# A change to a kernel

A Trainium2 kernel in Tile for eight cores. Each change is traced through the code before it is run; then its result is given, and at the end why.

## The inputs

From the reference program:

~~~python
D_MODEL = 2048
BATCH = 1
SEQ = 256
DEPTH = 2
N_META = 16
EPS = 1e-6
ATT_HEADS = 8
QK_NOPE = 128
QK_ROPE = 64
V_DIM = 128
Q_LORA = 512
KV_LORA = 256
ROPE_THETA = 10000.0
Q_BLOCK = 128
ATT_WIDTH = ATT_HEADS * V_DIM
SSM_GROUP = 16
SSM_WIDTH = D_MODEL - ATT_WIDTH
SSM_GROUPS = SSM_WIDTH // SSM_GROUP
SSM_STATE = 64
DT_MIN = 1e-3
DT_MAX = 1e-1
MIX_WIDTH = ATT_WIDTH + SSM_WIDTH
IN_COLS = Q_LORA + KV_LORA + QK_ROPE + SSM_WIDTH
D_FF = 5632
N_EXPERTS = 8
TOP_K = 2
D_FF_EXPERT = 1408
N_DENSE = (DEPTH + 1) // 2
N_MOE = DEPTH // 2
kernel_name = "hybrid_mla_s5_moe_encoder"
F32 = jnp.float32
~~~

The reference program's inputs, by name, type and shape, before any split over the cores:

~~~text
x: bfloat16 [1, 256, 2048]
meta_tokens: bfloat16 [16, 2048]
mix_norm: bfloat16 [2, 2048]
w_in: bfloat16 [2, 2048, 1856]
q_norm: bfloat16 [2, 512]
w_uq: bfloat16 [2, 512, 1536]
kv_norm: bfloat16 [2, 256]
w_ukv: bfloat16 [2, 256, 2048]
ssm_lambda_re: bfloat16 [2, 2, 64, 64]
ssm_lambda_im: bfloat16 [2, 2, 64, 64]
ssm_log_step: bfloat16 [2, 2, 64]
ssm_b_re: bfloat16 [2, 2, 64, 64, 16]
ssm_b_im: bfloat16 [2, 2, 64, 64, 16]
ssm_c_re: bfloat16 [2, 2, 64, 16, 64]
ssm_c_im: bfloat16 [2, 2, 64, 16, 64]
ssm_d: bfloat16 [2, 1024]
ssm_w_glu: bfloat16 [2, 1024, 1024]
attn_out_norm: bfloat16 [2, 1024]
ssm_out_norm: bfloat16 [2, 1024]
w_out: bfloat16 [2, 2048, 2048]
ffn_norm: bfloat16 [2, 2048]
dense_w_gate: bfloat16 [1, 2048, 5632]
dense_w_up: bfloat16 [1, 2048, 5632]
dense_w_down: bfloat16 [1, 5632, 2048]
moe_router: bfloat16 [1, 2048, 8]
moe_w_gate: bfloat16 [1, 8, 2048, 1408]
moe_w_up: bfloat16 [1, 8, 2048, 1408]
moe_w_down: bfloat16 [1, 8, 1408, 2048]
final_norm: bfloat16 [2048]
~~~

## The kernel

This version passes the check below. Parts that the changes do not touch are left out, as marked.

~~~python
import math
import numpy as np
from concourse import mybir
import concourse.bass as bass
F16 = mybir.dt.float16
BF = mybir.dt.bfloat16
F32 = mybir.dt.float32
U16 = mybir.dt.uint16
ALU = mybir.AluOpType
AF = mybir.ActivationFunctionType
AX = mybir.AxisListType
L = 272
META = 16
EPS = 1e-6
G8 = [list(range(8))]
R1, R2, R3, S, P = 0, 45056, 90112, 114688, 136960
MAGIC = 12582912.0
TWO_PI = 6.283185
def input_shard_spec():
    c8 = ("core_a", "core_b", "hbm")
    return {
        "w_uq": (None, None, c8),
# ... lines 23 to 43 left out
def _rope_consts():
    inv = 10000.0 ** (-np.arange(0, 64, 2, dtype=np.float64) / 64)
    ang = inv[:, None] * np.arange(L, dtype=np.float64)[None, :]
    c, s = np.cos(ang), np.sin(ang)
    cs = np.concatenate([c, c, s, s], 0)
    cd = np.concatenate([c, c, c, c], 0)
    sd = np.concatenate([s, s, s, s], 0)
    return cs, cd, sd
def kernel(tc, ins, outs):
    nc = tc.nc
    out = outs[0]
    V, A, PE, GP, SP = nc.vector, nc.scalar, nc.tensor, nc.gpsimd, nc.sync
# ... lines 56 to 62 left out
    NT = np.stack([nE, nE, nF, nF]).reshape(1, -1).repeat(128, 0)
    NM = np.stack([nE, nF]).reshape(1, -1).repeat(128, 0)
# ... lines 65 to 70 left out
    c4 = np.concatenate([(kk_[:, None] < kk_[None, :]).astype(np.float16), np.ones((128, 128), np.float16), np.tile(kk_[None, :].astype(np.float16), (128, 1))], 1)
# ... lines 72 to 75 left out
    rows = np.arange(832)
# ... lines 77 to 92 left out
    with tc.manual_schedule(engines={mybir.EngineType.SP, mybir.EngineType.PE, mybir.EngineType.DVE, mybir.EngineType.Activation, mybir.EngineType.Pool}), tc.sbuf_pool(name="main", bufs=1) as pool, tc.psum_pool(name="ps", bufs=8) as pp:
        cnt = [0]
        def T(off, shape, dt, name):
            cnt[0] += 1
            return pool.tile(list(shape), dt, offset=off, name=f"{name}_{cnt[0]}", tag=f"{name}_{cnt[0]}")
        def PS():
            cnt[0] += 1
            return pp.tile([128, 512], F32, name="ps", tag="ps")
        def mm(o, l, r, st, sp):
            PE.matmul(o, lhsT=l, rhs=r, start=st, stop=sp)
        def warm(n):
            if not n:
                return
            wps = PS()
            for _ in range(n):
                mm(wps[:, :], I16[:], I16[:].unsqueeze(1).to_broadcast([128, 4, 128]), True, True)
        def xchg(dst, src, repeat=None, rearrange=None):
            with tc.collective(replica_groups=G8, shared_outs=[dst], sems=1) as cc:
                (recv,) = cc.sems
                inc = cc.remote_dma_broadcast_einops(dst.bitcast(U16), src.bitcast(U16), remote_sem=recv, repeat=repeat, rearrange=rearrange)
                cc.wait_inc(recv, inc, acquire=[dst])
        class Multi:
            def __init__(self, dsts):
                self.cm = tc.collective(replica_groups=G8, shared_outs=dsts, sems=len(dsts))
                self.cc = self.cm.__enter__()
                self.sems = list(self.cc.sems)
            def send(self, dst, src, **kw):
                sem = self.sems.pop(0)
                inc = self.cc.remote_dma_broadcast_einops(dst.bitcast(U16), src.bitcast(U16), remote_sem=sem, **kw)
                self.cc.wait_inc(sem, inc, acquire=[dst])
                if not self.sems:
                    self.cm.__exit__(None, None, None)
        def xchgs(items):
            with tc.collective(replica_groups=G8, shared_outs=[d for d, *_ in items], sems=len(items)) as cc:
                incs = []
                for sem, (d, prep, kw) in zip(cc.sems, items):
                    srcap = prep()
                    incs.append(cc.remote_dma_broadcast_einops(d.bitcast(U16), srcap.bitcast(U16), remote_sem=sem, **kw))
                for sem, inc, (d, *_) in zip(cc.sems, incs, items):
                    cc.wait_inc(sem, inc, acquire=[d])
        gdump = nc.dram_tensor("gdump", [16, 4], F16, kind="Internal")
        gcnt = [0]
        def gate(t):
            g = gcnt[0]
            gcnt[0] += 1
            SP.dma_start(out=gdump[g:g + 1, 0:2], in_=t)
        pof = [P + 57184]
        def small(shape, dt, name):
            n = int(np.prod(shape[1:])) * (4 if dt == F32 else 2)
            t = T(pof[0], shape, dt, name)
            pof[0] += (n + 31) // 32 * 32
            assert pof[0] <= 196608 - 512
            return t
# ... lines 146 to 152 left out
        XS = R2 + 28672
# ... lines 154 to 162 left out
        A.dma_start(out=ldt[:], in_=ins["ssm_log_step"].rearrange("l d g -> (l d g)").unsqueeze(0).to_broadcast([128, 32]))
        A.dma_start(out=C2[:], in_=d_c2[:, :])
        A.dma_start(out=gb[:], in_=ins["mix_norm"][0].rearrange("(k p) -> k p", p=128))
        PH = C2[:, 0:4]
        NT4 = C2[:, 4:68].rearrange("p (tj d) -> p tj d", d=2)
        NM2 = C2[:, 68:100].rearrange("p (tj d) -> p tj d", d=2)
        RJ = C2[:, 100:135]
        SGN = C2[:, 135:136]
        HPI = C2[:, 136:137]
        MHALF = C2[:, 137:145]
        ident = C1[:, 0:128]
        CS = C1[:, 128:400]
        C3 = T(P + 1600, [128, 544], F32, "c3")
        COSD, SIND = C3[:, 0:272], C3[:, 272:544]
# ... lines 177 to 180 left out
        IBF = T(P + 4544, [128, 128], BF, "ibf")
# ... lines 182 to 186 left out
        H = T(P + 4800, [128, 2, L], F32, "h")
        smw = {}
        def load_win(l, part):
            w = smw.setdefault(l, {})
            if part == 0:
                w["win"] = T(S, [128, 16, 232], BF, "win")
            wi = ins["w_in"][l].rearrange("(k p) f -> p k f", p=128)
            for h in range(2):
                ks = slice(8 * h, 8 * h + 8)
                if part == 0:
                    SP.dma_start(out=w["win"][:, ks, 0:104], in_=wi[:, ks, bass.ds(pid * 104, 104)])
                else:
                    SP.dma_start(out=w["win"][:, ks, 104:232], in_=wi[:, ks, bass.ds(pid * 128 + 832, 128)])
# ... lines 200 to 212 left out
        def load_glu(l):
            w = smw[l]
            w["wglu"] = T(S + 15616, [128, 8, 128], BF, "wglu")
            SP.dma_start(out=w["wglu"][:], in_=ins["ssm_w_glu"][l].rearrange("(k p) f -> p k f", p=128))
            w["wout"] = T(S + 7424, [128, 16, 256], BF, "wout")
            for h in range(4):
                SP.dma_start(out=w["wout"][:, 4 * h:4 * h + 4, :], in_=ins["w_out"][l, 512 * h:512 * h + 512].rearrange("(k p) f -> p k f", p=128))
        rawb = T(P + 36832, [64, 2, 1024], BF, "rawb")
        rawc = T(R3 + 14848, [64, 16, 2, 64], BF, "rawc")
        def load_raw(i):
            nm = ("ssm_b_re", "ssm_b_im", "ssm_c_re", "ssm_c_im")[i]
            r = slice(32 * (i % 2), 32 * (i % 2) + 32)
            for dup in range(2):
                if i < 2:
                    SP.dma_start(out=rawb[r, dup, :], in_=ins[nm].rearrange("l d g a b -> (l d g) (a b)"))
                else:
                    SP.dma_start(out=rawc[r, :, dup, :], in_=ins[nm].rearrange("l d g a b -> (l d g) a b"))
        gsc = nc.dram_tensor("gsc", [2, 832], BF, kind="Internal")
# ... lines 231 to 242 left out
        def load_w0(k0, k1):
            for k in range(k0, k1):
                ksl = slice(128 * k, 128 * k + 128)
                SP.dma_start(out=W0[k // 8][:, k % 8, 0:704], in_=ins["dense_w_gate"][0, ksl, :])
                SP.dma_start(out=W0[k // 8][:, k % 8, 768:1408], in_=ins["dense_w_up"][0, ksl, 0:640])
        def load_w0_tail():
            for h in range(2):
                SP.dma_start(out=W0[h][:, :, 704:768], in_=ins["dense_w_up"][0, 1024 * h:1024 * h + 1024, 640:704].rearrange("(k p) f -> p k f", p=128))
        prm_b = small([128, 2, 8], BF, "prm_b")
        prm = small([128, 2, 8], F32, "prm")
# ... lines 253 to 256 left out
        def load_prm():
            for l in range(2):
                SP.dma_start(out=prm_b[0:104, l, 0:1], in_=gsc[l, bass.ds(pid * 104, 104)].unsqueeze(1))
        def load_prm2():
            for l in range(2):
                SP.dma_start(out=prm_b[:, l, 1:2], in_=ins["attn_out_norm"][l].unsqueeze(1))
                SP.dma_start(out=prm_b[:, l, 2:3], in_=ins["ssm_out_norm"][l].unsqueeze(1))
                SP.dma_start(out=prm_b[:, l, 3:5], in_=ins["ffn_norm"][l].rearrange("(k p) -> p k", p=128))
                SP.dma_start(out=prm_b[:, l, 5:7], in_=ins["mix_norm"][l, bass.ds(pid * 256, 256)].rearrange("(k p) -> p k", p=128))
                SP.dma_start(out=dtT[:, l, :], in_=ins["ssm_d"][l].rearrange("(g c) -> c g", c=16))
        onec = small([128, 4], BF, "onec")
# ... lines 268 to 280 left out
        def load_rest0():
            SP.dma_start(out=xo[0][0:16, :], in_=ins["meta_tokens"][:, bass.ds(pid * 256, 256)])
            SP.dma_start(out=xo[0][16:128, :], in_=ins["x"][0, 0:112, bass.ds(pid * 256, 256)])
            SP.dma_start(out=xo[1][:, :], in_=ins["x"][0, 112:240, bass.ds(pid * 256, 256)])
            SP.dma_start(out=xo[2][0:16, :], in_=ins["x"][0, 240:256, bass.ds(pid * 256, 256)])
            load_glu(0)
            SP.dma_start(out=wr[:], in_=ins["moe_router"][0, bass.ds(pid * 256, 256), :].rearrange("(k p) e -> p k e", p=128))
            SP.dma_start(out=e8[:], in_=d_e8[bass.ds(pid * 128, 128), :])
            load_prm2()
            load_w0(4, 16)
            load_w0_tail()
        lamT = small([128, 2, 32], F32, "lamT")
        RAW = T(R2 + 24576, [128, 4, 16, 32], F16, "RAW")
        dtv = small([128, 32], F32, "dtv")
        def ssm_lam():
            ps = PS()
            V.tensor_copy(lamt[:, :, 1, :], lamt[:, :, 0, :])
            for i in range(2):
                mm(ps[:, 32 * i:32 * i + 32], lamt[:, i].rearrange("r a b -> r (a b)"), IBF[0:32, 0:32], True, True)
            V.tensor_copy(lamT[:].rearrange("p a b -> p (a b)"), ps[:, 0:64])
            A.activation(out=dtv[:], in_=ldt[:], func=AF.Exp)
        def ssm_raw(i):
            for h in range(2):
                ps = PS()
                for c8 in range(8):
                    c = 8 * h + c8
                    if i == 0:
                        src = rawb[:].rearrange("r u (p c) -> r c (u p)", c=16)[:, c, :]
                    else:
                        src = rawc[:, c].rearrange("r u p -> r (u p)")
                    mm(ps[:, 64 * c8:64 * c8 + 64], src, IBF[0:64, 0:64], True, True)
                A.copy(RAW[:, 2 * i:2 * i + 2, 8 * h:8 * h + 8, :], ps[:].rearrange("p (c i r) -> p i c r", c=8, i=2))
        def build_ssm(l, B0, B):
            sl = slice(16 * l, 16 * l + 16)
            n = [0]
            def sm():
                n[0] += 64
                assert n[0] <= 1536
                return T(B0 + n[0] - 64, [128, 16], F32, "bs")
            def tt(o, a, b, op):
                V.tensor_tensor(out=o, in0=a, in1=b, op=op)
            def fl2(t):
                return t.rearrange("p a b -> p (a b)")
            ZA = B0 + 1536
# ... lines 325 to 329 left out
            def nfrac(o, a, t):
                V.tensor_scalar(out=t, in0=a, scalar1=MAGIC, scalar2=None, op0=ALU.add)
                V.scalar_tensor_tensor(out=o, in0=t, scalar=MAGIC, in1=a, op0=ALU.subtract, op1=ALU.subtract)
# ... lines 333 to 363 left out
            COS = T(P + 15776, [128, 16, 35], F32, "COS")
            SIN = T(P + 18016, [128, 16, 35], F32, "SIN")
# ... lines 366 to 379 left out
            SE = GP
            def st(o, a, b, op):
                SE.tensor_tensor(out=o, in0=a, in1=b, op=op)
# ... lines 383 to 396 left out
            def pterm(o, ta, xa):
                tt(o, tT[:, ta].unsqueeze(2).to_broadcast(sh), xa.unsqueeze(1).to_broadcast(sh), ALU.mult)
            EG = T(ZA, [128, 8, 16, 16], F16, "EG")
            tmpb = T(ZA + 4096, [128, 8, 16, 16], F16, "tmpb")
            ET = T(P + 22496, [128, 16, 128], F16, "ET") if l else T(R3 + 14848, [128, 16, 192], F16, "ET")
            Fm = T(P + 26592, [128, 8, 16, 16], F16, "Fm")
            F2 = T(P + 30688, [128, 128, 16], F16, "F2")
            M = T(P + 34784, [128, 8, 128], F16, "M")
# ... lines 405 to 444 left out
            KC = T(ZA, [128, 8, 240], F16, "KC")
# ... lines 446 to 481 left out
            yield
        def rs_tok(ms_src, n, name, eps=False):
            r = T(misc(n * 4), [128, n], F32, name)
            if eps:
                V.tensor_scalar(out=r[:], in0=ms_src, scalar1=EPS, scalar2=None, op0=ALU.add)
                ms_src = r[:]
            GP.tensor_tensor(out=r[:], in0=ms_src, in1=MHALF[:, 0:n], op=ALU.pow)
            return r
        mof = [0]
        def misc(nbytes):
            nb = (nbytes + 31) // 32 * 32
            if mof[0] + nb > 1024:
                mof[0] = 0
            o = P + 50688 + mof[0]
            mof[0] += nb
            return o
        def rows_of(dst, cols, tts, doff, scale=None):
            ps = PS()
            w = tts[-1][1] - tts[0][0]
            for j, (a, b) in enumerate(tts):
                a0 = a - tts[0][0]
                mm(ps[:, a0:a0 + b - a], cols[0:b - a, j:j + 1].to_broadcast([b - a, 128]), ident[0:b - a, 0:b - a], True, True)
            A.copy(dst, ps[:, 0:w])
            return ps
        def part_ss(sqs, col, tts, base):
            ps = PS()
            for j, (a, b) in enumerate(tts):
                for i, s in enumerate(sqs):
                    mm(ps[:, j:j + 1], s[:, a - base:a - base + 128], col, i == 0, i == len(sqs) - 1)
            return ps
        T0 = [(0, 128), (128, 256), (256, 272)]
# ... lines 513 to 516 left out
        B = {}
        bgen = build_ssm(0, R3, B)
        next(bgen)
        XT = T(P + 6976, [128, 16, L], BF, "xt0")
# ... lines 521 to 525 left out
        def xtr(k0, k1):
            for k in range(k0, k1):
                ps = PS()
                for j, (a, b) in enumerate(T0):
                    mm(ps[:, a:b], xt[j][0:b - a, 128 * k:128 * k + 128], IBF[0:b - a, 0:b - a], True, True)
                if k % 2 == 0:
                    V.tensor_copy(XT[:, k, :], ps[:, 0:L])
                else:
                    A.copy(XT[:, k, :], ps[:, 0:L])
# ... lines 535 to 539 left out
        def ssq(j):
            a, b = T0[j]
            if j == 2:
                A.activation(out=junk[:, 0:256], in_=xq[:], func=AF.Square, scale=2048.0 ** -0.5, accum_out=sq8[:])
                return
            A.activation(out=junk[0:b - a, :], in_=xt[j][0:b - a, :], func=AF.Square, scale=2048.0 ** -0.5, accum_out=ss0[0:b - a, j:j + 1])
        def wfold(h):
            ks = slice(8 * h, 8 * h + 8)
            gbc = lambda n: gm0[:, ks].unsqueeze(2).to_broadcast([128, 8, n])
            GP.tensor_tensor(out=wg32[:, ks], in0=win0[:, ks, 0:104], in1=gbc(104), op=ALU.mult)
            GP.tensor_copy(whi[:, ks], wg32[:, ks])
        def ufold(h):
            ks = slice(8 * h, 8 * h + 8)
            gbc = lambda n: gm0[:, ks].unsqueeze(2).to_broadcast([128, 8, n])
            GP.tensor_tensor(out=wu0[:, ks], in0=win0[:, ks, 104:232], in1=gbc(128), op=ALU.mult)
        def wfold2(h):
            ks = slice(8 * h, 8 * h + 8)
            V.tensor_tensor(out=wlo[:, ks], in0=wg32[:, ks], in1=whi[:, ks], op=ALU.subtract)
        ssq(0)
        ssq(1)
        ssq(2)
        V.tensor_reduce(out=sel8[:], in_=ident.rearrange("p (t c) -> p t c", c=8), axis=AX.X, op=ALU.add)
        ps = PS()
        mm(ps[:, 0:16], gb[:], IBF[0:16, 0:16], True, True)
# ... lines 564 to 569 left out
        ps = PS()
        mm(ps[0:16, 0:1], sel8[:], sq8[:], True, True)
        V.tensor_copy(ss0[0:16, 2:3], ps[0:16, 0:1])
        warm(4)
        rh0t = rs_tok(ss0[:], 3, "rh0", True)
        wfold2(0)
        wfold2(1)
        ufold(0)
        ufold(1)
        def prep0():
            V.tensor_copy(mkb[0:104, :], mkf[0:104, :])
            V.tensor_copy(prm[:, :, 0:1], prm_b[:, :, 0:1])
        def own_h():
            for m in range(2):
                ps = PS()
                for j, (a, b) in enumerate(T0):
                    mm(ps[:, a:b], xo[j][0:b - a, 128 * m:128 * m + 128], IBF[0:b - a, 0:b - a], True, True)
                A.copy(H[:, m, :], ps[:, 0:L])
        def send_A(l, gcol, q0, tts, hsq):
            w = L - q0
            n3 = len(tts)
            mA = T(P + 56064, [128, 2 * w + 2 * n3], F16, "mA")
            if n3 == 3:
                GP.memset(hsq[:, :, L:384], 0.0)
            for g in range(2):
                V.tensor_scalar(out=mA[:, g * w:(g + 1) * w], in0=H[:, g, q0:L], scalar1=prm[:, l, gcol + g:gcol + g + 1], scalar2=None, op0=ALU.mult)
            for g in range(2):
                A.activation(out=hsq[:, g, 0:w], in_=H[:, g, q0:L], func=AF.Square)
            ps = part_ss([hsq[:, 0], hsq[:, 1]], onec[:, 0:1], tts, q0)
            mv = mA[:, 2 * w:].bitcast(F32)
            V.tensor_scalar(out=mv, in0=ps[:, 0:n3], scalar1=EPS / 8, scalar2=None, op0=ALU.add)
            XG = T(P + 6976, [128, 8, 2 * w + 2 * n3], F16, "XG")
            xchg(XG[:], mA[:], repeat="R p f -> S p R f")
            warm(10)
            ms = T(misc(12), [128, n3], F32, "msA")
            V.tensor_reduce(out=ms[:], in_=XG[:, :, 2 * w:].bitcast(F32).rearrange("p r c -> p c r"), axis=AX.X, op=ALU.add)
            r = rs_tok(ms[:], n3, "rA")
            return XG, r
        def mixer(l, get_x, rh, B, TA, W, loads, hooks):
            hk = lambda nm: hooks.get(nm, lambda: None)()
            q0 = 0 if l == 0 else META
            nq = L - q0
            tq = T0 if l == 0 else T1
            n3 = len(tq)
            XO = P + 6976
            nh = 1 if l else 2
            CW = nh * L
            psc, psu = PS(), PS()
            cws = [lambda k: W["win"][:, k, 0:104]] if l else [lambda k: whi[:, k, :], lambda k: wlo[:, k, :]]
            uw = (lambda k: W["win"][:, k, 104:232]) if l else (lambda k: wu0[:, k, :])
            Rh = T(TA + 22272, [128, L], F32, "Rh")
            for k in range(16):
                mm(psc[0:104, 0:L], cws[0](k), get_x(k), k == 0, l == 1 and k == 15)
            rows_of(Rh[:], rh(), T0, TA + 19104)
            hk("rows")
            for cw in cws[1:]:
                for k in range(16):
                    mm(psc[0:104, 0:L], cw(k), get_x(k), False, k == 15)
            for k in range(8):
                mm(psu[:, 0:L], uw(k), get_x(k), k == 0, False)
            sq = T(TA + 14208, [128, 384], BF, "sqc")
            GP.memset(sq[:, L:], 0.0)
            if l:
                mC = T(P + 51712, [128, CW + 12], F16, "mC")
                GP.memset(mC[:], 0.0)
            else:
                mC = mC0
            c32 = T(TA + 13120, [128, L], F32, "c32")
            V.tensor_tensor(out=c32[0:104, :], in0=psc[0:104, 0:L], in1=Rh[0:104, :], op=ALU.mult)
            A.activation(out=sq[0:104, 0:L], in_=c32[0:104, :], func=AF.Square)
            if l:
                V.tensor_scalar(out=mC[0:104, 0:L], in0=c32[0:104, :], scalar1=prm[0:104, l, 0:1], scalar2=None, op0=ALU.mult)
            else:
                cg = T(TA + 20640, [128, L], F32, "cg")
                V.tensor_scalar(out=cg[0:104, :], in0=c32[0:104, :], scalar1=prm[0:104, l, 0:1], scalar2=None, op0=ALU.mult)
                V.tensor_copy(mC[0:104, 0:L], cg[0:104, :])
                V.tensor_tensor(out=mC[0:104, L:2 * L], in0=cg[0:104, :], in1=mC[0:104, 0:L], op=ALU.subtract)
            ps = PS()
            for j, (a, b) in enumerate(T0):
                mm(ps[:, j:j + 1], sq[0:104, a:a + 128], mkb[0:104, 1:2], True, True)
            for j, (a, b) in enumerate(tq):
                mm(ps[:, 3 + j:4 + j], sq[0:104, a:a + 128], mkb[0:104, 0:1], True, True)
            mv = mC[:, CW:].bitcast(F32)
            V.tensor_scalar(out=mv[:, 0:3 + n3], in0=ps[:, 0:3 + n3], scalar1=EPS / 8, scalar2=None, op0=ALU.add)
            CG = T(P + 36832, [128, 8, L + 12], F16, "CG") if l else T(R2 + 28672, [128, 8, CW + 12], F16, "CG")
            xchg(CG[:], mC[:], repeat="R p f -> S p R f")
            loads(0, CG[0:1, 0, 0:2])
            for k in range(8, 16):
                mm(psu[:, 0:L], uw(k), get_x(k), False, k == 15)
            hk("postC")
            def ssm():
                u16 = T(TA, [128, L], F16, "u16")
                V.tensor_tensor(out=u16[:], in0=psu[:, 0:L], in1=Rh[:], op=ALU.mult)
                ut = T(TA + 544, [34, 8, 8, 16], F16, "ut")
                for hf in range(2):
                    ps = PS()
                    for t in range(4):
                        mm(ps[0:34, 128 * t:128 * t + 128], u16[:, 4 * hf + t::8], I16[:], True, True)
                    dst = ut[:, :, 4 * hf:4 * hf + 4, :].rearrange("k g t c -> k t g c")
                    srcp = ps[0:34, :].rearrange("k (t g c) -> k t g c", t=4, g=8)
                    if hf == 0:
                        V.tensor_copy(dst, srcp)
                    else:
                        A.copy(dst, srcp)
                U = T(TA + 2592, [128, 8, 34], F16, "U")
                ps = PS()
# ... lines 676 to 682 left out
                Hs = T(TA + 10912, [128, 16, 35], F16, "Hs")
                fl = lambda t: t.rearrange("p a b -> p (a b)")
                GP.memset(v[:, :, 0:1], 0.0)
                for d in range(2):
# ... lines 687 to 709 left out
                for hf in range(2):
                    ps = PS()
                    for j in range(4):
                        g = 4 * hf + j
                        o = ps[0:34, 128 * j:128 * j + 128]
                        for d in range(2):
                            mm(o, Hc[:, 8 * d + g, 0:34], B["F"][:, :, 8 * d + g], d == 0, False)
                            mm(o, Hs[:, 8 * d + g, 0:34], B["F2"][:, :, 8 * d + g], False, False)
                        mm(o, U[:, g, :], B["M"][:, g, :], False, True)
                    dst = ysb[:, :, 4 * hf:4 * hf + 4, :].rearrange("k t g c -> k g t c")
                    srcp = ps[0:34, :].rearrange("k (g t c) -> k g t c", t=8, g=4)
                    if hf == 0:
                        V.tensor_copy(dst, srcp)
                    else:
                        A.copy(dst, srcp)
                psy = PS()
                for t in range(8):
                    mm(psy[:, t:L:8], ysb[:, t].rearrange("k g c -> k (g c)"), I16[0:34, 0:34], True, True)
                y = psy[:, q0:L]
                w1 = T(TA + 3136, [128, nq], F32, "w1")
                w2 = T(TA + 4224, [128, nq], F32, "w2")
                g2 = T(TA + 12032, [128, nq], F32, "g2")
                A.activation(out=w1[:], in_=y, func=AF.Square)
                V.tensor_scalar(out=w1[:], in0=w1[:], scalar1=0.044715, scalar2=1.0, op0=ALU.mult, op1=ALU.add)
                V.tensor_tensor(out=w1[:], in0=w1[:], in1=y, op=ALU.mult)
                A.activation(out=w2[:], in_=w1[:], func=AF.Tanh, scale=math.sqrt(2.0 / math.pi))
                mG = T(P + 52288, [128, nq], F16, "mG")
                V.scalar_tensor_tensor(out=mG[:], in0=w2[:], scalar=1.0, in1=y, op0=ALU.add, op1=ALU.mult)
                V.scalar_tensor_tensor(out=g2[:], in0=w2[:], scalar=1.0, in1=y, op0=ALU.add, op1=ALU.mult)
                GG = T(P + 41376, [128, 8, nq], F16, "GG")
                OG = T(S if l else P + 36832, [128, 8, nq + 2 * n3], F16, "OG")
                SG = T(P + 45728, [128, 8, nq + 2 * n3], F16, "SG")
                mx_ = Multi([GG[:], OG[:], SG[:]])
                mxs.append((mx_, OG, SG))
                mx_.send(GG[:], mG[:], repeat="R p f -> S p R f")
                loads(1, GG[0:1, 0, 0:2])
                yield (g2, GG)
            def att():
                V.tensor_scalar(out=W["wq"][:, :, 192:224], in0=W["wq"][:, :, 160:192], scalar1=-1.0, scalar2=None, op0=ALU.mult)
                V.tensor_copy(W["wq"][:, :, 224:256], W["wq"][:, :, 128:160])
                if l == 0:
                    V.tensor_copy(selb[:], self_[:])
                msc = T(misc(24), [128, 3 + n3], F32, "msc")
                V.tensor_reduce(out=msc[:], in_=CG[:, :, CW:CW + 6 + 2 * n3].bitcast(F32).rearrange("p r c -> p c r"), axis=AX.X, op=ALU.add)
                rc = rs_tok(msc[:], 3 + n3, "rc")
                rkv = rc[:, 0:3]
                yield
                Rk = T(TA + 15840, [128, L], F32, "Rk")
                rows_of(Rk[:], rkv, T0, TA + 19104)
                yield
                qn = T(XO, [128, nq], F32, "qn")
# ... lines 761 to 764 left out
                for h in range(nh):
                    hs = slice(h * L, h * L + L)
                    for s in range(4):
                        mm(psk[:, 0:L], W["wkv"][:, s, 0:128], CG[:, 4 + s, hs], s + h == 0, s == 3 and h == nh - 1)
                    mm(pa[:, 0:L], selb[:, 0:128], CG[:, 7, hs], h == 0, h == nh - 1)
                    mm(pb[:, 0:L], selb[:, 128:256], CG[:, 7, hs], h == 0, h == nh - 1)
# ... lines 771 to 796 left out
                PT = T(XO + 6752, [128, 3, nq], F16, "PT")
# ... lines 798 to 868 left out
            if l:
                OG = next(ga)
# ... lines 871 to 873 left out
            if not l:
                OG = next(ga)
            def glu():
# ... lines 877 to 882 left out
                if n3 == 3:
                    GP.memset(sq3[:, nq:], 0.0)
                A.activation(out=sq3[:, 0:nq], in_=g2[:], func=AF.Square, scale=0.25)
                V.tensor_scalar(out=mS[:, 0:nq], in0=g2[:], scalar1=prm[:, l, 2:3], scalar2=0.25, op0=ALU.mult, op1=ALU.mult)
                ps = part_ss([sq3[:]], onec[:, 1:2], tq, q0)
                mv = mS[:, nq:].bitcast(F32)
                V.tensor_scalar(out=mv, in0=ps[:, 0:n3], scalar1=EPS / 8, scalar2=None, op0=ALU.add)
                mx_, OG, SG = mxs[0]
                mx_.send(SG[:], mS[:], repeat="R p f -> S p R f")
                return SG
            SG = glu()
            def omm(pw, buf, kb0, m):
                for k in range(8):
                    mm(pw[m][:, 0:nq], W["wout"][:, kb0 + k, 128 * m:128 * m + 128], buf[:, k, 0:nq], k == 0, k == 7)
            def oadd(pw, R, m):
                t = T(TA + 3136 + 1088 * m, [128, nq], F32, "wo")
                V.tensor_tensor(out=t[:], in0=pw[m][:, 0:nq], in1=R[:], op=ALU.mult)
                V.tensor_tensor(out=H[:, m, q0:L], in0=H[:, m, q0:L], in1=t[:], op=ALU.add)
            po, pz = [PS(), PS()], [PS(), PS()]
            def orow_r(buf):
                ms = T(misc(12), [128, n3], F32, "ms")
                V.tensor_reduce(out=ms[:], in_=buf[:, :, nq:].bitcast(F32).rearrange("p r c -> p c r"), axis=AX.X, op=ALU.add)
                return rs_tok(ms[:], n3, "rs")
            def orow_R(r, ro):
                R = T(ro, [128, nq], F32, "R")
                rows_of(R[:], r[:], tq, TA + 19104)
                return R
            rO = orow_r(OG)
            omm(po, OG, 0, 0)
            omm(po, OG, 0, 1)
            RO = orow_R(rO, TA + 16928)
            rS = orow_r(SG)
            omm(pz, SG, 8, 0)
            RS = orow_R(rS, TA + 18016)
            oadd(po, RO, 0)
            oadd(po, RO, 1)
            omm(pz, SG, 8, 1)
            oadd(pz, RS, 0)
            oadd(pz, RS, 1)
        def glu_hid(pg, pu, R, R05, n, hid_out, i, base, rows=128):
            a = T(base, [128, n], F32, "ga")
            b = T(base + 1088, [128, n], F32, "gb")
            t = T(base + 2176 + 1088 * (i % 2), [128, n], F32, "gt")
            V.tensor_tensor(out=a[0:rows], in0=pg, in1=R[0:rows], op=ALU.mult)
            V.tensor_tensor(out=b[0:rows], in0=pu, in1=R05[0:rows], op=ALU.mult)
            A.activation(out=t[0:rows], in_=a[0:rows], func=AF.Tanh, scale=0.5)
            V.scalar_tensor_tensor(out=t[0:rows], in0=t[0:rows], scalar=1.0, in1=a[0:rows], op0=ALU.add, op1=ALU.mult)
            V.tensor_tensor(out=hid_out, in0=t[0:rows], in1=b[0:rows], op=ALU.mult)
        def loads0(step, t):
            if step == 0:
                gate(t)
                load_rest0()
        def rows0():
            prep0()
            next(bgen)
            next(bgen)
        def postC0():
            ssm_raw(0)
        def postU0():
            ssm_raw(1)
            next(bgen)
            next(bgen)
        def nx():
            next(bgen)
        def nxx():
            next(bgen)
            next(bgen)
        def nx2():
            next(bgen)
            next(bgen)
            warm(4)
            next(bgen)
        def att1():
            for _ in bgen:
                pass
            A.activation(out=sq8[:], in_=sq8[:], func=AF.Exp)
            V.tensor_copy(prm[:, :, 1:8], prm_b[:, :, 1:8])
            own_h()
        mixer(0, lambda k: XT[:, k, :], lambda: rh0t[:], B, R2, smw[0], loads0, {"rows": rows0, "postC": postC0, "postU": postU0, "att0": nx2, "att0b": nx, "rot": nxx, "att1b": nx, "att1": att1})
        hsq = T(R2 + 5312, [128, 2, 384], BF, "hsq")
        XG, rA = send_A(0, 3, 0, T0, hsq)
        gate(XG[0:1, 0, 0:2])
        DD = T(R3, [128, 6, 2048], BF, "DD")
        for k in range(6):
            n = 128 if k < 5 else 64
            if n == 64:
                GP.memset(DD[64:128, k, :], 0.0)
            SP.dma_start(out=DD[0:n, k, :], in_=ins["dense_w_down"][0, 128 * k:128 * k + n, :])
# ... lines 971 to 974 left out
        MG = [T(R2 + 22528 * i, [128, 8, 1408], BF, "MG") for i in range(2)]
        MU = [T(R1 + 22528 * i, [128, 8, 1408], BF, "MU") for i in range(2)]
        def load_moe(t, nm, k0, k1):
            for k in range(k0, k1):
                SP.dma_start(out=t[k // 8][:, k % 8, :], in_=ins[nm][0, 0, 128 * k:128 * k + 128, :])
        B1 = {}
        bgen = build_ssm(1, R2 + 28672, B1)
        RF = T(P + 49024, [128, L], F32, "RF")
        load_moe(MG, "moe_w_gate", 0, 8)
        hid = T(P + 45728, [128, 6, L], F16, "hid0")
        GP.memset(hid[64:128, 5, :], 0.0)
        wsel = lambda k: (W0[k // 8], k % 8)
        xk = lambda k: XG[:, k // 2, (k % 2) * L:(k % 2 + 1) * L]
        for f in range(5):
            pg, pu = PS(), PS()
            for o, w in ((pg, 0), (pu, 768)):
                for k in range(16):
                    t, kk = wsel(k)
                    mm(o[:, 0:L], t[:, kk, w + 128 * f:w + 128 * f + 128], xk(k), k == 0, k == 15)
                if f == 0 and w == 0:
                    rows_of(RF[:], rA[:], T0, P + 36832)
                    for _ in range(3):
                        next(bgen)
            glu_hid(pg[:, 0:L], pu[:, 0:L], RF, RF, L, hid[:, f, :], f, P + 51712)
            next(bgen)
            if f == 1:
                next(bgen)
        pg = PS()
        for k in range(16):
            t, kk = wsel(k)
            mm(pg[:, 0:L], t[:, kk, 640:768], xk(k), k == 0, k == 15)
        glu_hid(pg[0:64, 0:L], pg[64:128, 0:L], RF, RF, L, hid[0:64, 5, :], 5, P + 51712, rows=64)
        src = [T(P + 6976 + 4352 * g, [128, 8, L], F16, "a2s") for g in range(2)]
        dst = [T(P + 36832 + 4352 * g, [128, 8, L], F16, "a2d") for g in range(2)]
        for m in [2 * i for i in range(8)] + [2 * i + 1 for i in range(8)]:
            ps = PS()
            for k in range(6):
                mm(ps[:, 0:L], DD[:, k, 128 * m:128 * m + 128], hid[:, k, :], k == 0, k == 5)
            if (m // 2) % 2 == 0:
                V.tensor_scalar(out=src[m % 2][:, m // 2, :], in0=ps[:, 0:L], scalar1=0.5, scalar2=None, op0=ALU.mult)
            else:
                A.activation(out=src[m % 2][:, m // 2, :], in_=ps[:, 0:L], func=AF.Copy, scale=0.5)
            if m == 2:
                for _ in bgen:
                    pass
                load_moe(MG, "moe_w_gate", 8, 12)
            if m >= 14:
                xchg(dst[m % 2][:], src[m % 2][:], rearrange="R p S f -> S p R f")
        for m in range(2):
            ps = PS()
            for r in range(8):
                mm(ps[:, 0:L], I16[:], dst[m][:, r, :], r == 0, r == 7)
            V.tensor_tensor(out=H[:, m, :], in0=H[:, m, :], in1=ps[:, 0:L], op=ALU.add)
        NQ = 256
        hsq = T(R3 + 5312, [128, 2, 384], BF, "hsq")
        XG1, rA1 = send_A(1, 5, 0, T0, hsq)
        gate(XG1[0:1, 0, 0:2])
        load_moe(MG, "moe_w_gate", 12, 16)
        def loads1(step, t):
            gate(t)
            if step == 0:
                load_moe(MU, "moe_w_up", 0, 16)
        mixer(1, lambda k: XG1[:, k // 2, (k % 2) * L:(k % 2 + 1) * L], lambda: rA1[:], B1, R3, smw[1], loads1, {})
        MD1 = T(R3, [128, 6, 2048], BF, "MD1")
        MD2 = T(S, [128, 5, 2048], BF, "MD2")
        C4 = T(P + 1600, [128, 384], F16, "c4")
        SP.dma_start(out=C4[:], in_=d_c4[:, :])
        TRI, ON16, IOTA = C4[:, 0:128], C4[:, 128:256], C4[:, 256:384]
        V.tensor_tensor(out=wrg[:], in0=wr[:], in1=prm[:, 1, 3:5].unsqueeze(2).to_broadcast([128, 2, 8]), op=ALU.mult)
        hg = T(P + 56064, [128, 2, NQ], F16, "hg")
        for g in range(2):
            V.tensor_scalar(out=hg[:, g, :], in0=H[:, g, META:L], scalar1=prm[:, 1, 3 + g:4 + g], scalar2=None, op0=ALU.mult)
        hsq = T(R3 + 23360, [128, 2, NQ], BF, "hsq")
        for g in range(2):
            A.activation(out=hsq[:, g, :], in_=H[:, g, META:L], func=AF.Square)
        pst, psl = [PS(), PS()], PS()
        for j in range(2):
            for g in range(2):
                mm(psl[:, 9 * j:9 * j + 8], H[:, g, META + 128 * j:META + 128 * j + 128], wrg[:, g, :], g == 0, g == 1)
        for j in range(2):
            for g in range(2):
                mm(pst[j][:, 128 * g:128 * g + 128], hg[:, g, 128 * j:128 * j + 128], I16[:], True, True)
            for g in range(2):
                mm(psl[:, 9 * j + 8:9 * j + 9], hsq[:, g, 128 * j:128 * j + 128], onec[:, 0:1], g == 0, g == 1)
        mL = T(P + 52736, [128, 36], F16, "mL")
        V.tensor_copy(mL[:].bitcast(F32), psl[:, 0:18])
        XL = T(P + 52832, [128, 8, 36], F16, "XL")
# ... lines 1062 to 1065 left out
        def prep_x():
            A.copy(mT[:, 0:256], pst[0][:, 0:256])
            V.tensor_copy(mT[:, 256:512], pst[1][:, 0:256])
            return mT[:]
        def prep_r():
            V.tensor_copy(rsrc[:].rearrange("p s g t -> p g s t"), H[:, :, META:L].rearrange("p g (s t) -> p g s t", s=8))
            return rsrc[:]
# ... lines 1073 to 1084 left out
        QS = T(P + 54912, [128, 128], F32, "QS")
        GP.tensor_tensor(out=qs1[:], in0=ident[:, 0:32], in1=ident[:, 32:64], op=ALU.add)
        GP.tensor_tensor(out=qs1[:], in0=qs1[:], in1=ident[:, 64:96], op=ALU.add)
        GP.tensor_tensor(out=qs1[:], in0=qs1[:], in1=ident[:, 96:128], op=ALU.add)
        GP.tensor_copy(QS[:].rearrange("p (q t) -> p q t", q=4), qs1[:].unsqueeze(1).to_broadcast([128, 4, 32]))
        qo = [P + 27392]
        def Q(shape, dt, name):
            n = int(np.prod(shape[1:])) * (2 if dt in (F16, BF) else 4)
            t = T(qo[0], shape, dt, name)
            qo[0] += (n + 31) // 32 * 32
            assert qo[0] <= P + 28640
            return t
        lgm = Q([128, 2, 9], F32, "lgm")
        V.tensor_reduce(out=lgm[:].rearrange("p j c -> p (j c)"), in_=XL[:].bitcast(F32).rearrange("p r c -> p c r"), axis=AX.X, op=ALU.add)
# ... lines 1099 to 1102 left out
        V.tensor_tensor(out=lo8[:], in0=lgm[:, :, 0:8], in1=e8[:].unsqueeze(1).to_broadcast([128, 2, 8]), op=ALU.mult)
        lo = Q([128, 2], F32, "lo")
        V.tensor_reduce(out=lo[:], in_=lo8[:], axis=AX.X, op=ALU.add)
        mask = Q([128, 2], F32, "mask")
        V.tensor_tensor(out=mask[:], in0=lo[:], in1=m8[:, :, 1], op=ALU.is_ge)
# ... lines 1108 to 1117 left out
        V.tensor_tensor(out=mr[:], in0=mask[:], in1=rr[:], op=ALU.mult)
        pos = Q([128, 4], F32, "pos")
        V.tensor_copy(pos[:, 0:3], psp[:, 0:3])
        ST = T(P + 19872, [128, 2, 128], F16, "ST")
        SG_ = T(P + 20896, [128, 2, 128], F16, "SGt")
        S2 = T(P + 20384, [128, 2, 128], F16, "S2")
        XA = T(P + 45728, [128, 16, 128], F16, "XA")
        hid = T(P + 24576, [128, 11, 128], F16, "hid1")
        Y = T(P + 15776, [128, 2048], F16, "Y")
        src = T(P + 28640, [128, 8, 16, 32], F16, "a2s")
        dst = T(P + 36832, [128, 8, 16, 32], F16, "a2d")
# ... lines 1129 to 1133 left out
        V.tensor_tensor(out=ga[:, :, 0], in0=m8[:, :, 1], in1=m8[:, :, 0], op=ALU.subtract)
        V.tensor_tensor(out=ga[:, :, 1], in0=lo[:], in1=m8[:, :, 0], op=ALU.subtract)
        V.tensor_tensor(out=ga[:], in0=ga[:], in1=rr[:].unsqueeze(2).to_broadcast([128, 2, 2]), op=ALU.mult)
        A.activation(out=ga[:], in_=ga[:], func=AF.Exp)
        go = Q([128, 2], F32, "go")
        V.tensor_scalar(out=go[:], in0=ga[:, :, 0], scalar1=2.0, scalar2=2.0, op0=ALU.mult, op1=ALU.add)
        V.reciprocal(out=go[:], in_=go[:])
        V.tensor_tensor(out=go[:], in0=go[:], in1=ga[:, :, 1], op=ALU.mult)
        V.tensor_tensor(out=go[:], in0=go[:], in1=mask[:], op=ALU.mult)
        def moe_gather():
            for q in range(4):
                ps = PS()
                for i in range(4):
                    k = 4 * q + i
                    for j in range(2):
                        mm(ps[:, 128 * i:128 * i + 128], XT2[:, k // 2, 256 * j + 128 * (k % 2):256 * j + 128 * (k % 2) + 128], ST[:, j, :], j == 0, j == 1)
                o = XA[:, 4 * q:4 * q + 4, :].rearrange("p a b -> p (a b)")
                if q % 2 == 0:
                    V.tensor_copy(o, ps[:])
                else:
                    A.copy(o, ps[:])
        def moe_s2():
            for j in range(2):
                V.tensor_scalar(out=SG_[:, j, :], in0=IOTA, scalar1=pos[:, j:j + 1], scalar2=go[:, j:j + 1], op0=ALU.is_equal, op1=ALU.mult)
            ps = PS()
            for j in range(2):
                mm(ps[:, 128 * j:128 * j + 128], SG_[:, j, :], I16[:], True, True)
            A.copy(S2[:].rearrange("p j t -> p (j t)"), ps[:, 0:256])
# ... lines 1162 to 1174 left out
            def scatter(q):
                for m in range(4 * q, 4 * q + 4):
                    ps = PS()
                    mm(ps[:, 0:256], Y[:, 128 * m:128 * m + 128], S2[:].rearrange("p j t -> p (j t)"), True, True)
                    o = src[:, :, 4 * (m % 4) + m // 4, :]
                    i_ = ps[:, 0:256].rearrange("p (s t) -> p s t", s=8)
                    if not first:
                        V.tensor_tensor(out=o, in0=o, in1=i_, op=ALU.add)
                    elif m % 2 == 0:
                        V.tensor_copy(o, i_)
                    else:
                        A.copy(o, i_)
# ... lines 1187 to 1225 left out
        V.tensor_scalar(out=msf[:], in0=psn[:, 0:1], scalar1=EPS, scalar2=None, op0=ALU.add)
        rf = rs_tok(msf[:], 1, "rf")
        ov = out[0].rearrange("(r t) (q f) -> q t r f", r=8, q=4)
        FG = [T(P + 6976 + 4096 * h, [128, 8, 256], BF, "FG") for h in range(2)]
        mF = [T(P + 19072 + 512 * h, [128, 256], BF, "mF") for h in range(2)]
        def prep_f(h):
            V.scalar_tensor_tensor(out=mF[h][:], in0=pso[h][:, 0:256], scalar=rf[:, 0:1], in1=gft[:, 256 * h:256 * h + 256], op0=ALU.mult, op1=ALU.mult)
            return mF[h][:]
# ... lines 1234 to 1238 left out
~~~

## The check

Each version is built for the chip and then run in the instruction-level simulator with its race detector on. The run must end, and the outputs must be finite and agree with the reference within bounds. A version can fail by a data race, a semaphore race, a deadlock, NaN or inf, wrong values, a read of memory that it has not written, or a refusal by the build. The simulator fills memory that was never written with NaN and refuses most reads of bytes that still belong to an earlier tile. Tile gives a tile its slot at its first write; tiles of one tag take their slots in the order in which the code first writes them, while other ready work may be reordered; a deadlock over slots is found when the kernel is built.

## Change 1, to the kernel above

~~~diff
--- before.py
+++ after.py
@@ -585,26 +585,26 @@
                 for j, (a, b) in enumerate(T0):
                     mm(ps[:, a:b], xo[j][0:b - a, 128 * m:128 * m + 128], IBF[0:b - a, 0:b - a], True, True)
                 A.copy(H[:, m, :], ps[:, 0:L])
-        def send_A(l, gcol, q0, tts, hsq):
-            w = L - q0
-            n3 = len(tts)
-            mA = T(P + 56064, [128, 2 * w + 2 * n3], F16, "mA")
-            if n3 == 3:
-                GP.memset(hsq[:, :, L:384], 0.0)
+        def send_A(l, gcol, hsq, pre, mx, XGs, fill):
+            mA = [T(P + 56064 + 544 * g, [128, L + 6 * g], F16, "mA") for g in range(2)]
+            GP.memset(hsq[:, :, L:384], 0.0)
             for g in range(2):
-                V.tensor_scalar(out=mA[:, g * w:(g + 1) * w], in0=H[:, g, q0:L], scalar1=prm[:, l, gcol + g:gcol + g + 1], scalar2=None, op0=ALU.mult)
-            for g in range(2):
-                A.activation(out=hsq[:, g, 0:w], in_=H[:, g, q0:L], func=AF.Square)
-            ps = part_ss([hsq[:, 0], hsq[:, 1]], onec[:, 0:1], tts, q0)
-            mv = mA[:, 2 * w:].bitcast(F32)
-            V.tensor_scalar(out=mv, in0=ps[:, 0:n3], scalar1=EPS / 8, scalar2=None, op0=ALU.add)
-            XG = T(P + 6976, [128, 8, 2 * w + 2 * n3], F16, "XG")
-            xchg(XG[:], mA[:], repeat="R p f -> S p R f")
-            warm(10)
-            ms = T(misc(12), [128, n3], F32, "msA")
-            V.tensor_reduce(out=ms[:], in_=XG[:, :, 2 * w:].bitcast(F32).rearrange("p r c -> p c r"), axis=AX.X, op=ALU.add)
-            r = rs_tok(ms[:], n3, "rA")
-            return XG, r
+                pre(g)
+                V.tensor_scalar(out=mA[g][:, 0:L], in0=H[:, g, :], scalar1=prm[:, l, gcol + g:gcol + g + 1], scalar2=None, op0=ALU.mult)
+                A.activation(out=hsq[:, g, 0:L], in_=H[:, g, :], func=AF.Square)
+                if g == 0:
+                    mx.send(XGs[0][:], mA[0][:], repeat="R p f -> S p R f")
+            ps = part_ss([hsq[:, 0], hsq[:, 1]], onec[:, 0:1], T0, 0)
+            V.tensor_scalar(out=mA[1][:, L:].bitcast(F32), in0=ps[:, 0:3], scalar1=EPS / 8, scalar2=None, op0=ALU.add)
+            mx.send(XGs[1][:], mA[1][:], repeat="R p f -> S p R f")
+            warm(fill)
+        def recv_A(XGs):
+            ms = T(misc(12), [128, 3], F32, "msA")
+            V.tensor_reduce(out=ms[:], in_=XGs[1][:, :, L:].bitcast(F32).rearrange("p r c -> p c r"), axis=AX.X, op=ALU.add)
+            return rs_tok(ms[:], 3, "rA")
+        def a_tiles():
+            return [T(P + 6976 + 4352 * g, [128, 8, L + 6 * g], F16, "XG") for g in range(2)]
+        KE = [2 * i for i in range(8)] + [2 * i + 1 for i in range(8)]
         def mixer(l, get_x, rh, B, TA, W, loads, hooks):
             hk = lambda nm: hooks.get(nm, lambda: None)()
             q0 = 0 if l == 0 else META
@@ -618,14 +618,18 @@
             cws = [lambda k: W["win"][:, k, 0:104]] if l else [lambda k: whi[:, k, :], lambda k: wlo[:, k, :]]
             uw = (lambda k: W["win"][:, k, 104:232]) if l else (lambda k: wu0[:, k, :])
             Rh = T(TA + 22272, [128, L], F32, "Rh")
-            for k in range(16):
-                mm(psc[0:104, 0:L], cws[0](k), get_x(k), k == 0, l == 1 and k == 15)
+            KO = KE if l else list(range(16))
+            for i, k in enumerate(KO):
+                if l and i == 8:
+                    for i_, k_ in enumerate(KO[:8]):
+                        mm(psu[:, 0:L], uw(k_), get_x(k_), i_ == 0, False)
+                mm(psc[0:104, 0:L], cws[0](k), get_x(k), i == 0, l == 1 and i == 15)
             rows_of(Rh[:], rh(), T0, TA + 19104)
             hk("rows")
             for cw in cws[1:]:
                 for k in range(16):
                     mm(psc[0:104, 0:L], cw(k), get_x(k), False, k == 15)
-            for k in range(8):
+            for k in range(0 if l else 8):
                 mm(psu[:, 0:L], uw(k), get_x(k), k == 0, False)
             sq = T(TA + 14208, [128, 384], BF, "sqc")
             GP.memset(sq[:, L:], 0.0)
@@ -654,7 +658,7 @@
             CG = T(P + 36832, [128, 8, L + 12], F16, "CG") if l else T(R2 + 28672, [128, 8, CW + 12], F16, "CG")
             xchg(CG[:], mC[:], repeat="R p f -> S p R f")
             loads(0, CG[0:1, 0, 0:2])
-            for k in range(8, 16):
+            for k in KO[8:]:
                 mm(psu[:, 0:L], uw(k), get_x(k), False, k == 15)
             hk("postC")
             def ssm():
@@ -730,9 +734,8 @@
                 w2 = T(TA + 4224, [128, nq], F32, "w2")
                 g2 = T(TA + 12032, [128, nq], F32, "g2")
                 A.activation(out=w1[:], in_=y, func=AF.Square)
-                V.tensor_scalar(out=w1[:], in0=w1[:], scalar1=0.044715, scalar2=1.0, op0=ALU.mult, op1=ALU.add)
-                V.tensor_tensor(out=w1[:], in0=w1[:], in1=y, op=ALU.mult)
-                A.activation(out=w2[:], in_=w1[:], func=AF.Tanh, scale=math.sqrt(2.0 / math.pi))
+                V.scalar_tensor_tensor(out=w1[:], in0=w1[:], scalar=1.0 / 0.044715, in1=y, op0=ALU.add, op1=ALU.mult)
+                A.activation(out=w2[:], in_=w1[:], func=AF.Tanh, scale=0.044715 * math.sqrt(2.0 / math.pi))
                 mG = T(P + 52288, [128, nq], F16, "mG")
                 V.scalar_tensor_tensor(out=mG[:], in0=w2[:], scalar=1.0, in1=y, op0=ALU.add, op1=ALU.mult)
                 V.scalar_tensor_tensor(out=g2[:], in0=w2[:], scalar=1.0, in1=y, op0=ALU.add, op1=ALU.mult)
@@ -917,8 +920,7 @@
             oadd(po, RO, 0)
             oadd(po, RO, 1)
             omm(pz, SG, 8, 1)
-            oadd(pz, RS, 0)
-            oadd(pz, RS, 1)
+            return lambda m: oadd(pz, RS, m)
         def glu_hid(pg, pu, R, R05, n, hid_out, i, base, rows=128):
             a = T(base, [128, n], F32, "ga")
             b = T(base + 1088, [128, n], F32, "gb")
@@ -958,10 +960,12 @@
             A.activation(out=sq8[:], in_=sq8[:], func=AF.Exp)
             V.tensor_copy(prm[:, :, 1:8], prm_b[:, :, 1:8])
             own_h()
-        mixer(0, lambda k: XT[:, k, :], lambda: rh0t[:], B, R2, smw[0], loads0, {"rows": rows0, "postC": postC0, "postU": postU0, "att0": nx2, "att0b": nx, "rot": nxx, "att1b": nx, "att1": att1})
+        fin = mixer(0, lambda k: XT[:, k, :], lambda: rh0t[:], B, R2, smw[0], loads0, {"rows": rows0, "postC": postC0, "postU": postU0, "att0": nx2, "att0b": nx, "rot": nxx, "att1b": nx, "att1": att1})
         hsq = T(R2 + 5312, [128, 2, 384], BF, "hsq")
-        XG, rA = send_A(0, 3, 0, T0, hsq)
-        gate(XG[0:1, 0, 0:2])
+        XG = a_tiles()
+        send_A(0, 3, hsq, fin, Multi([t[:] for t in XG]), XG, 5)
+        rA = recv_A(XG)
+        gate(XG[1][0:1, 0, 0:2])
         DD = T(R3, [128, 6, 2048], BF, "DD")
         for k in range(6):
             n = 128 if k < 5 else 64
@@ -984,27 +988,29 @@
         hid = T(P + 45728, [128, 6, L], F16, "hid0")
         GP.memset(hid[64:128, 5, :], 0.0)
         wsel = lambda k: (W0[k // 8], k % 8)
-        xk = lambda k: XG[:, k // 2, (k % 2) * L:(k % 2 + 1) * L]
+        xk = lambda k: XG[k % 2][:, k // 2, 0:L]
         for f in range(5):
             pg, pu = PS(), PS()
-            for o, w in ((pg, 0), (pu, 768)):
-                for k in range(16):
+            for o, w, ks in ((pg, 0, KE[:8]), (pu, 768, KE[:8]), (pg, 0, KE[8:]), (pu, 768, KE[8:])) if f == 0 else ((pg, 0, KE), (pu, 768, KE)):
+                for k in ks:
                     t, kk = wsel(k)
                     mm(o[:, 0:L], t[:, kk, w + 128 * f:w + 128 * f + 128], xk(k), k == 0, k == 15)
-                if f == 0 and w == 0:
+                if f == 0 and w == 0 and ks[-1] == 15:
                     rows_of(RF[:], rA[:], T0, P + 36832)
                     for _ in range(3):
                         next(bgen)
+                elif f and w == 0:
+                    next(bgen)
+                    if f == 1:
+                        next(bgen)
             glu_hid(pg[:, 0:L], pu[:, 0:L], RF, RF, L, hid[:, f, :], f, P + 51712)
-            next(bgen)
-            if f == 1:
-                next(bgen)
         pg = PS()
         for k in range(16):
             t, kk = wsel(k)
             mm(pg[:, 0:L], t[:, kk, 640:768], xk(k), k == 0, k == 15)
         glu_hid(pg[0:64, 0:L], pg[64:128, 0:L], RF, RF, L, hid[0:64, 5, :], 5, P + 51712, rows=64)
-        src = [T(P + 6976 + 4352 * g, [128, 8, L], F16, "a2s") for g in range(2)]
+        XG1 = a_tiles()
+        src = [T(o, [128, 8, L], F16, "a2s") for o in (R1, R1 + 4352)]
         dst = [T(P + 36832 + 4352 * g, [128, 8, L], F16, "a2d") for g in range(2)]
         for m in [2 * i for i in range(8)] + [2 * i + 1 for i in range(8)]:
             ps = PS()
@@ -1014,27 +1020,34 @@
                 V.tensor_scalar(out=src[m % 2][:, m // 2, :], in0=ps[:, 0:L], scalar1=0.5, scalar2=None, op0=ALU.mult)
             else:
                 A.activation(out=src[m % 2][:, m // 2, :], in_=ps[:, 0:L], func=AF.Copy, scale=0.5)
-            if m == 2:
+            if m == 0:
+                next(bgen)
+            if m == 8:
                 for _ in bgen:
                     pass
                 load_moe(MG, "moe_w_gate", 8, 12)
+            if m == 14:
+                mx1 = Multi([dst[0][:], dst[1][:], XG1[0][:], XG1[1][:]])
             if m >= 14:
-                xchg(dst[m % 2][:], src[m % 2][:], rearrange="R p S f -> S p R f")
-        for m in range(2):
+                mx1.send(dst[m % 2][:], src[m % 2][:], rearrange="R p S f -> S p R f")
+        def sum_dst(m):
             ps = PS()
             for r in range(8):
                 mm(ps[:, 0:L], I16[:], dst[m][:, r, :], r == 0, r == 7)
             V.tensor_tensor(out=H[:, m, :], in0=H[:, m, :], in1=ps[:, 0:L], op=ALU.add)
         NQ = 256
         hsq = T(R3 + 5312, [128, 2, 384], BF, "hsq")
-        XG1, rA1 = send_A(1, 5, 0, T0, hsq)
-        gate(XG1[0:1, 0, 0:2])
+        send_A(1, 5, hsq, sum_dst, mx1, XG1, 3)
+        rA1 = recv_A(XG1)
+        gate(XG1[1][0:1, 0, 0:2])
         load_moe(MG, "moe_w_gate", 12, 16)
         def loads1(step, t):
             gate(t)
             if step == 0:
                 load_moe(MU, "moe_w_up", 0, 16)
-        mixer(1, lambda k: XG1[:, k // 2, (k % 2) * L:(k % 2 + 1) * L], lambda: rA1[:], B1, R3, smw[1], loads1, {})
+        fin = mixer(1, lambda k: XG1[k % 2][:, k // 2, 0:L], lambda: rA1[:], B1, R3, smw[1], loads1, {})
+        fin(0)
+        fin(1)
         MD1 = T(R3, [128, 6, 2048], BF, "MD1")
         MD2 = T(S, [128, 5, 2048], BF, "MD2")
         C4 = T(P + 1600, [128, 384], F16, "c4")
~~~

### Trace

1. The diff, hunk by hunk.
 - `send_A`: one `mA` becomes two tiles at P+56064 and P+56608. There are two sends on a `Multi` passed in, a `pre(g)` call per half, and `warm(fill)`. `recv_A`, `a_tiles` and `KE` are new.
 - `mixer` head: chunk order `KO`. For layer 1, `psu`'s first eight chunks go between the halves of `psc`.
 - `mixer` after CG: `for k in KO[8:]`.
 - `ssm`: the GELU argument is refactored.
 - End of `mixer`: the `pz` adds are returned as a lambda.
 - Layer 0 call: `fin`, two XG tiles, and a gate on `XG[1]`.
 - Dense FFN: interleaved order for f=0, `next(bgen)` moved, `src` moved to R1, `XG1` made early.
 - m loop: `bgen` drained at m==8, and `mx1` with four semaphores.
 - Reduction becomes `sum_dst`; layer 1 call; `fin(0)`, `fin(1)`.

2. Bytes of `mA`. `mA[0]` takes 272·2 = 544, P+56064 to P+56608. `mA[1]` takes 278·2 = 556, P+56608 to P+57164. `pof` starts at P+57184, so there is no overlap. `mA[1][:, L:]` starts at byte 544 of a 4-aligned tile and holds 6 halves, which is 3 fp32. The three statistics fit.

3. Bytes of XG. `XG[0]` takes 8·272·2 = 4352, P+6976 to P+11328. `XG[1]` takes 8·278·2 = 4448, to P+15776. COS of `build_ssm` starts exactly at P+15776, so the two touch without overlapping. The row pitch of `XG[1]` is 556 bytes, a multiple of 4, so the fp32 view in `recv_A` is legal. The old tile also ended at P+15776.

4. Is the chunk mapping right? Before: `XG[:, k // 2, (k % 2) * L:...]`, core k//2, half k%2. Now `XG[k % 2][:, k // 2, 0:L]`, where `XG[g]` holds half g from every rank. k=0 gives XG[0] rank 0; k=7 gives XG[1] rank 3; k=15 gives XG[1] rank 7. The mapping is the same.

5. Accumulation flags in `mixer`.
 - Layer 1, `KE` = 0,2,..,14,1,..,15. `psc` starts at i=0 and stops at i=15.
 - At i=8 eight `psu` matmuls run on k=0..14 even, with start at i_=0. Then `psc` goes on with k=1. `KO[8:]` = 1,3,..,15 finishes `psu` with stop at k=15. Each chunk appears once.
 - Two groups are open at once. The Trainium skill's PSUM page says a second `first_mm` in one bank clears the first group's bits. Here `psc, psu = PS(), PS()`, and each PS tile fills a whole 2 KiB bank, so the clearing does not reach across.
 - Layer 0: KO is 0..15, `psu` takes 0..7 then 8..15, as before. `psc` start is at i=0, with its stop in the `wlo` pass.

6. Dense f=0 order: pg on KE[:8], pu on KE[:8], pg on KE[8:], pu on KE[8:]. Start falls at k=0 and stop at k=15, each in its own bank. The condition `ks[-1] == 15` is true on trip three (KE[:8] ends in 14), so `rows_of(RF…)` and three `next(bgen)` run once, before `glu_hid` reads RF. For f=1..4, `ks` is KE ending in 15, but the `f == 0` test sends these to the `elif`.

7. Does the generator run dry at a bare `next`? Old count before the drain: 3 + 5 + 1 = 9. New: 3 at f=0, 2 at f=1, 1 each at f=2,3,4, which makes 8; m==0 adds one, making 9. The m order is 0,2,4,6,8, so m==8 drains afterwards. The count is equal and no StopIteration appears.

8. Do moved `bgen` steps collide with anything? The printed layer-1 build tiles lie in P+15776..P+36832 (M ends at 34784+2048 = 36832) and from R2+28672. XG ends at P+15776, `dst` begins at P+36832, and `hid`, RF and the glu scratch lie above. MG chunks 8 to 11 land in `MG[1]` at R2+22528, which overlaps RAW and the build scratch, but `load_moe(MG, …, 8, 12)` still follows the drain in code. PSUM: `pg` is held while `bgen` takes banks and `pu` is not yet written. At f=0 the old code already did this, and slots are given at first write, so `pu`'s earlier `PS()` call reserves nothing.

9. `src` at R1..R1+8704. Who holds R1? `MU` has R1 as its base, but its first write is in `loads1`, after the sends that read `src`. The W0 definition is left out; R1 to R2 is 45056 = 2·22528, matching it. If it lives there, its last readers are the `hid` 5 matmuls, coded before the first `src` write, and Tile waits for the readers. With `src` gone from P+6976, XG1 can be claimed while `src` is still being sent. `MU`'s load then waits for the tracked reads of `src`.

10. `mx1` semaphores. At m==14: `Multi([dst0, dst1, XG1_0, XG1_1])` holds 4. Pops: m=14 sends dst[0] and m=15 (15%2=1) sends dst[1], leaving 2. `send_A` sends `XGs[0]` at g=0, and `XGs[1]` empties the list and exits. Order and list agree. In layer 0 the two-item Multi empties likewise. No other collective opens between enter and exit: between them lie matmuls, copies, the scales and squares, `sum_dst`, the memset and `part_ss`. Mixer's Multi for GG, OG and SG exits in `glu`, before `fin` is returned.

11. Can a peer write XG1 too early? Entry declares all four outs at m==14. The old XG's last readers (hid 5 matmuls, the `recv_A` reduce, the gate DMA) are coded earlier. `dst`'s bytes held OG and GG of layer 0, read in mixer 0. Could entry wait on something later? No later instruction reads those old tiles, and every core runs the same order, so no cycle forms.

12. Per-send waits: `send` waits immediately for its dst. Layer 1: wait for dst[0], dst[1], then `sum_dst(0)` reads dst[0]; the XG1[0] send needs only H[:,0] and mA[0]; then `sum_dst(1)`. H[:, g] is updated by `pre(g)` before both the scale and the square.

13. Deferred `fin`. `oadd(pz, RS, m)` uses "wo" tiles at TA+3136 and TA+4224, ending TA+5312. `hsq` at R2+5312 (1536 bytes) begins exactly there. RS at R2+18016 is not under `hsq`. The first MG write at R2 comes after `send_A`. `pz` keeps at most two banks, until its adds in `pre(0)` and `pre(1)`; `part_ss` takes one and `warm` takes one. Eight suffice. In layer 1, `fin(0)` and `fin(1)` come before MD1 and before H is read for `hg`.

14. `hsq` columns: memset covers 272..383, the squares 0..271, and part_ss reads up to 384. Both callers passed T0 and q0=0 before, so the fixed `T0, 0` changes nothing. In layer 1 the memset is now ahead of `sum_dst`; it waits on DD's last matmuls at m=15, which are already issued.

15. GELU: (y² + 1/0.044715)·y, scaled by 0.044715·sqrt(2/π), equals sqrt(2/π)(y + 0.044715y³). It has one PSUM input, `y`, and `w1` in SBUF: legal on VectorE. Values agree up to rounding.

16. Gates: the same number of calls, so `gdump` rows do not grow. `XG[1][0:1,0,0:2]` is F16 like gdump. `misc` use is unchanged. `mixer`'s printed yields sit inside `ssm` and `att`, so it returns the lambda normally.

17. Weighing: no printed line yields a fault. The riskiest new access is the early claim of XG1 over the old XG at m==14. It is closed by `src` moving to R1 and by XG's readers all preceding `mx1`. The unseen W0 placement and the four-semaphore collective held across compute leave some doubt. The forecast is a pass.

Verdict before the run: it passes the check (chance of passing: 86 in 100).

### Result

The version passed the check.

## Why change 1 passed

A near version deadlocked:

~~~text
concourse.bass_interp.DeadlockException: Deadlock detected!
Tile a2s_323_1566 (needed by I-1577, InstTensorScalarPtr from kernel.py::1020) is waiting for a slot of tag 'a2s_323' (without tag= or offset=, a tile's tag is its name) of pool 'main' (bufs=1); live tiles on the bytes of that tag's free slots: COS_273_1285, SIN_274_1286.
If tiles on the same bytes must be live at the same time, give one of them other bytes, for example with offset= or a larger ring window.
Core 0, ins I-1579, InstTensorTensor from kernel.py::321 deadlocked waiting for instruction I-1577, InstTensorScalarPtr from kernel.py::1020 to start in instruction I-1579
[cut]
~~~

From that version to this one:

~~~diff
--- before.py
+++ after.py
@@ -1011,5 +1011,5 @@
         glu_hid(pg[0:64, 0:L], pg[64:128, 0:L], RF, RF, L, hid[0:64, 5, :], 5, P + 51712, rows=64)
         XG1 = a_tiles()
-        src = [T(o, [128, 8, L], F16, "a2s") for o in (P + 15776, R1)]
+        src = [T(o, [128, 8, L], F16, "a2s") for o in (R1, R1 + 4352)]
         dst = [T(P + 36832 + 4352 * g, [128, 8, L], F16, "a2d") for g in range(2)]
         for m in [2 * i for i in range(8)] + [2 * i + 1 for i in range(8)]:
~~~

The tightest place is the new home of `src`. Its first write is at m=0 (`V.tensor_scalar(out=src[m % 2][:, m // 2, :]`), yet the layer 1 build is stepped at `if m == 0` and drained only at `if m == 8`. Whatever the drain, COS and SIN are still live when `src` needs its slot, since `mixer` reads them later, through `B1`.

COS takes P+15776 to P+18016 and SIN P+18016 to P+20256 (16·35·4 = 2240 bytes each). The near version put `src[0]` at P+15776, ending at P+20128, across both. The message names exactly that: the a2s tile waits for a slot held by COS and SIN, while a build InstTensorTensor waits for I-1577, that a2s write, to start. That later instruction, from line 321, is the `tt` helper, queued on VectorE behind I-1577; the releases of COS and SIN likely come no earlier. The message prints the rule: tiles live together need different bytes.

`for o in (R1, R1 + 4352)` keeps `src` in R1 to R1+8704, outside the build's printed tiles. MU, also at R1, is first written in `loads1`, later in code. W0's placement is left out; its last readers precede the loop. XG1 needs the old `src` bytes from P+6976, so `src` had to move.

On a chip. No chip run of this version is shown, and a pass in the simulator leaves that open.

The trace in hindsight. Step 9 carried it, backed by step 8's map of build tiles from P+15776; neither said that `src` is written at m=0, while COS and SIN are still live, so the risk the near version hit was closed only by implication.

Step 8 is false for f=0, though true for f=1 to 4: "`pu` is not yet written". At f=0 the `next(bgen)` calls now follow trip three, after `pu` took its first eight matmuls, so two banks are held, not one. The pass settles that the banks suffice.

Step 12 is false: "`send` waits immediately for its dst". `cc.wait_inc` only declares the count; later accesses to that dst wait.

Step 9 on W0 and step 10 on the OG send rest on left-out lines. The pass also settles the open doubt over a collective held across compute.

To carry over. When a generator builds tiles that later code still reads, list the bytes of its tiles still live and check every tile first written before their last readers against them, since under a manual schedule their releases can sit behind that write on the same queue.
